# A change to a kernel

A Trainium2 kernel in Tile. Each change is traced through the code before it is run; then its result is given, and at the end why.

## The inputs

From the reference program:

~~~python
D_MODEL = 1024
BATCH = 1
SEQ = 256
DEPTH = 1
CHUNK = 64
Q_BLOCK = 2 * CHUNK
HEAD_DIM = 64
CONV_CH = 256
CONV_W = 3
SB_HEADS = 6
FOX_HEADS = 6
SB_DIM = SB_HEADS * HEAD_DIM
FOX_DIM = FOX_HEADS * HEAD_DIM
D_MIX = CONV_CH + SB_DIM + FOX_DIM
D_IN = 3 * CONV_CH + 3 * SB_DIM + 3 * FOX_DIM + FOX_HEADS
N_MOD = 6
N_EXPERTS = 32
TOP_K = 4
D_EXPERT = D_MODEL
SWIGLU_ALPHA = 1.702
SWIGLU_LIMIT = 7.0
EPS = 1e-6
kernel_name = 'hybrid_conv_stickbreak_fox_moe_adaln'
_drawn_inputs = setup_inputs
def setup_inputs(seed: int = 0) -> dict:
    key = jax.random.key(seed)
    ks = jax.random.split(key, 24)
    nrm = jax.random.normal
    f32 = jnp.float32
    L, D, E = DEPTH, D_MODEL, N_EXPERTS
    return {
        'x': nrm(ks[0], (BATCH, SEQ, D), f32),
        'c': nrm(ks[1], (BATCH, D), f32),
        'norm1_g': 1.0 + 0.05 * nrm(ks[2], (L, D), f32),
        'w_ada': 0.5 * D ** -0.5 * nrm(ks[3], (L, D, N_MOD * D), f32),
        'b_ada': 0.02 * nrm(ks[4], (L, N_MOD * D), f32),
        'w_in': D ** -0.5 * nrm(ks[5], (L, D, D_IN), f32),
        'conv_w': CONV_W ** -0.5 * nrm(ks[6], (L, CONV_W, CONV_CH), f32),
        'sb_q_g': 1.0 + 0.05 * nrm(ks[7], (L, HEAD_DIM), f32),
        'sb_k_g': 1.0 + 0.05 * nrm(ks[8], (L, HEAD_DIM), f32),
        'fox_q_g': 1.0 + 0.05 * nrm(ks[9], (L, HEAD_DIM), f32),
        'fox_k_g': 1.0 + 0.05 * nrm(ks[10], (L, HEAD_DIM), f32),
        'fox_f_b': 2.0 + 0.5 * nrm(ks[11], (L, FOX_HEADS), f32),
        'out_norm_g': 1.0 + 0.05 * nrm(ks[12], (L, D_MIX), f32),
        'w_out': D_MIX ** -0.5 * nrm(ks[13], (L, D_MIX, D), f32),
        'norm2_g': 1.0 + 0.05 * nrm(ks[14], (L, D), f32),
        'router_w': D ** -0.5 * nrm(ks[15], (L, D, E), f32),
        'router_b': 0.01 * nrm(ks[16], (L, E), f32),
        'w_mlp1': D ** -0.5 * nrm(ks[17], (L, E, D, 2 * D_EXPERT), f32),
        'b_mlp1': 0.01 * nrm(ks[18], (L, E, 2 * D_EXPERT), f32),
        'w_mlp2': D_EXPERT ** -0.5 * nrm(ks[19], (L, E, D_EXPERT, D), f32),
        'b_mlp2': 0.01 * nrm(ks[20], (L, E, D), f32),
    }
def setup_inputs(seed=0):
    import zlib
    import numpy as np
    out = dict(_drawn_inputs(seed))
    spreads = {}
    factors = {'sb_q_g': 5.896,
     'sb_k_g': 6.644,
     'fox_q_g': 6.262,
     'fox_k_g': 5.046,
     'router_b': 3.484,
     'b_mlp1': 28.214,
     'b_mlp2': 34.867}
    for name, (base, spread) in spreads.items():
        noise = np.random.default_rng([zlib.crc32(name.encode()), seed]).standard_normal(out[name].shape)
        drawn = base * np.exp(spread * noise) if base else spread * noise
        out[name] = __import__('jax').numpy.asarray(drawn.astype(out[name].dtype))
    for name, factor in factors.items():
        out[name] = (out[name] * factor).astype(out[name].dtype)
    return out
~~~

## The kernel

This version passes the check below.

~~~python
import itertools
from contextlib import ExitStack, contextmanager, nullcontext
import concourse.bass as bass
import concourse.tile as tile
from concourse import mybir
from concourse.masks import make_identity
from concourse._compat import with_exitstack
F32 = mybir.dt.float32
F32R = mybir.dt.float32r
I32 = mybir.dt.int32
U32 = mybir.dt.uint32
AF = mybir.ActivationFunctionType
ALU = mybir.AluOpType
AX = mybir.AxisListType
PSUM = bass.MemoryType.PSUM
P = 128
D = 1024
KD = D // P
S = 256
NT = S // P
NE = 32
TOPK = 4
HD = 64
EPS = 1e-6
BIG = -1.0e30
BIGGEST = 3.4e38
CH = 2048
KINDS = {"l": 7, "h": 8, "x": 2, "c": 3}
RING = "lhhllccchlhhhxhhlllx"
CAP = 64
MORE = ((64, 32), (96, 64), (160, 64), (224, 32))
C_C, C_N1, C_N2, C_ON, C_CW, C_G = 0, 8, 16, 24, 32, 38
C_FB, C_RB, C_BC = 42, 48, 80
NP1 = 128
def bcast(ap, n):
    return ap.rearrange("p (a o) -> p a o", o=1).to_broadcast([ap.shape[0], ap.shape[1], n])
@with_exitstack
def trunk(ctx: ExitStack, tc: tile.TileContext, x_d, p1_d, p2_d, be_d, ada_d, win_d, wout_d, w1_d, w2_d, out_d):
    nc = tc.nc
    const = ctx.enter_context(tc.tile_pool(name="const", bufs=1))
    ring = ctx.enter_context(tc.tile_pool(name="ring", bufs=2))
    tmp = ctx.enter_context(tc.tile_pool(name="tmp", bufs=2))
    sm = ctx.enter_context(tc.tile_pool(name="sm", bufs=2))
    psA = ctx.enter_context(tc.tile_pool(name="psA", bufs=2, space=PSUM))
    psB = ctx.enter_context(tc.tile_pool(name="psB", bufs=2, space=PSUM))
    def big(kind, name):
        return ring.tile([P, CH], F32, tag=kind, bufs=KINDS[kind], name=name)
    def t2k(name, dtype=F32):
        return tmp.tile([P, 512], dtype, tag="t2", name=name)
    def t4o(name):
        return tmp.tile([P, 1024], F32, tag="o", bufs=1, name=name)
    def t1k(name, tag="aT"):
        return sm.tile([P, 256], F32, tag=tag, name=name)
    def pa(name):
        return psA.tile([P, 2, 512], F32, tag="A", name=name)
    def pj(name):
        return psB.tile([P, 512], F32, tag="J", name=name)
    def pb(name):
        return psB.tile([P, 512], F32, tag="B", name=name)
    last = []
    def mm(out, lhsT, rhs, start, stop):
        last[:] = [nc.tensor.matmul(out, lhsT, rhs, start=start, stop=stop, skip_group_check=True).ins]
    def turn(out, in_):
        last[:] = [nc.tensor.transpose(out, in_, ident).ins]
    def queue(*stages):
        for stage in stages:
            with tc.issue_after(last[0]) if last else nullcontext():
                stage()
    def mm3(out, lhsT, rhs, start, stop):
        for i, j in ((0, 0), (0, 1), (1, 0)):
            mm(out, lhsT[i].bitcast(F32R), rhs[j].bitcast(F32R), start and i + j == 0, stop and i == 1)
    def load(src, name, p=P, kind="l"):
        t = big(kind, name)[0:p, 0:src.shape[1]]
        nc.sync.dma_start(t, src)
        return t
    def split(t, name):
        hi, lo = big("h", f"{name}h"), big("h", f"{name}l")
        for i in range(2):
            cs = slice(i * CH // 2, (i + 1) * CH // 2)
            nc.scalar.copy(hi[:, cs].bitcast(F32R), t[:, cs])
            nc.vector.tensor_tensor(lo[:, cs].bitcast(F32R), t[:, cs], hi[:, cs], op=ALU.subtract)
        return hi, lo
    def view(pair, pattern, **kw):
        return tuple(t.rearrange(pattern, **kw) for t in pair)
    nc.scalar.preload_act_table_set("natural_log_exp_and_others")
    p1 = sm.tile([P, NP1], F32, tag="ox", name="p1")
    nc.scalar.dma_start(p1, p1_d)
    xr = const.tile([P, NT, D], F32, name="xr")
    nc.sync.dma_start(xr, x_d.rearrange("(t p) d -> p t d", p=P))
    fw, rw = t1k("fw"), t1k("rw")
    ident = const.tile([P, P], F32, name="ident")
    make_identity(nc, ident)
    one = const.tile([P, 1], F32, name="one")
    nc.vector.memset(one, 1.0)
    masks = big("c", "masks").rearrange("p (n c) -> p n c", c=P)
    nones, LT, NGE, zero, BD = (masks[:, i, :] for i in range(5))
    ONGT = masks[:, 5:7, :]
    NSB = masks[:, 7:10, :]
    NFX = masks[:, 10:13, :]
    ones = ONGT[:, 0, :]
    nc.vector.memset(ones, 1.0)
    nc.vector.memset(nones, -1.0)
    nc.vector.memset(zero, 0.0)
    def keep(out, src, fill, sign, op):
        nc.gpsimd.affine_select(out=out, in_=src, compare_op=op, fill=fill, base=0,
                                pattern=[[-sign, P]], channel_multiplier=sign)
    LE = sm.tile([P, P], F32, tag="ox", name="LE")
    keep(LE, ones, 0.0, -1, ALU.is_ge)
    keep(LT, ones, 0.0, -1, ALU.is_gt)
    keep(NGE, nones, 0.0, 1, ALU.is_ge)
    keep(ONGT[:, 1, :], ones, 0.0, 1, ALU.is_gt)
    GT = ONGT[:, 1, :]
    for t, sign, op in ((NSB, -1, ALU.is_gt), (NFX, 1, ALU.is_ge)):
        nc.vector.memset(t[:, 1, :], 0.0)
        for b in (0, 2):
            keep(t[:, b, :], zero, BIG, sign, op)
    nc.vector.memset(BD, 0.0)
    nc.vector.memset(BD[0:64, 0:64], 1.0)
    nc.vector.memset(BD[64:128, 64:128], 1.0)
    SELE = const.tile([P, NE], F32, name="SELE")
    for j in range(4):
        r = slice(32 * j, 32 * j + 32)
        nc.vector.tensor_copy(SELE[r, :], ident[r, r])
    SEL6 = SELE[:, 0:6]
    slots = const.tile([P, CAP + 32], F32, name="slots")
    iote = const.tile([P, NE], F32, name="iote")
    for t, base in ((slots, 1), (iote, 0)):
        n = t.shape[1]
        ints = t2k(f"iota{base}", I32)[:, 0:n]
        nc.gpsimd.iota(ints, pattern=[[1, n]], base=base, channel_multiplier=0)
        nc.vector.tensor_copy(t, ints)
    quarter = const.tile([P, 4], F32, name="quarter")
    nc.vector.memset(quarter, 0.0)
    for j in range(4):
        nc.vector.memset(quarter[32 * j:32 * j + 32, j:j + 1], 1.0)
    epsc = const.tile([P, 1], F32, name="epsc")
    nc.vector.memset(epsc, EPS)
    def rsqrt_mean(out, in_, n):
        nc.scalar.activation(out, in_, AF.Ln, scale=1.0 / n, bias=epsc)
        nc.scalar.activation(out, out, AF.Exp, scale=-0.5)
    hT2 = tuple(big("c", f"hT{i}").rearrange("p (k s) -> p k s", k=KD) for i in "hl")
    xn = big("x", "xn").rearrange("p (t d) -> p t d", t=NT)
    hT = big("x", "hT").rearrange("p (k s) -> p k s", k=KD)
    qkSB = big("x", "qkSB")
    v = big("x", "v").rearrange("p (t n) -> p t n", t=NT)
    ada, win, wout = {}, {}, {}
    order = "a0 a4 w0 a1 w6 a5 a2 a6 a3 a7 p0 w1 p1 w2 w3 w7 a8 a12 w4 a16 a9 w8 w5 a17 a10 a13 a11 w9 a14 a18 w10 a20 a15 w11 a19 a22 a23 a21 o1 o2 o3"
    for name in order.split():
        kind, c = name[0], int(name[1:])
        if kind == "p":
            nc.sync.dma_start((fw, rw)[c], p2_d[c])
        else:
            tiles, src = {"a": (ada, ada_d), "w": (win, win_d), "o": (wout, wout_d)}[kind]
            tiles[c] = load(src[c], name)
    b2 = const.tile([P, 256], F32, name="b2")
    nc.sync.dma_start(b2, be_d[:, 1024:1280])
    b1 = const.tile([P, 1024], F32, name="b1")
    b1_in = load(be_d[:, 0:1024], "b1in")
    SEL2 = const.tile([P, 64], F32, name="SEL2")
    for r in (slice(0, 64), slice(64, 128)):
        nc.vector.tensor_copy(SEL2[r, :].bitcast(F32R), ident[r, r])
    sel2 = SEL2.rearrange("p (q e) -> p q e", q=2)
    def split_biases():
        low = slice(64, 128)
        nc.scalar.copy(b1.bitcast(F32R), b1_in)
        nc.vector.tensor_tensor(b1[low, :].bitcast(F32R), b1_in[low, :], b1[low, :], op=ALU.subtract)
    silu = const.tile([P, KD], F32, name="silu")
    nc.scalar.activation(silu, p1[:, C_C:C_C + KD], AF.Exp, scale=-1.0)
    nc.vector.tensor_scalar(silu, silu, 1.0, None, op0=ALU.add)
    nc.vector.reciprocal(silu, silu)
    nc.vector.tensor_mul(silu, silu, p1[:, C_C:C_C + KD])
    silu_row = t4o("silurow")
    ps = pa("silurow").rearrange("p b n -> p (b n)")
    for k in range(KD):
        mm(ps[:, k * P:(k + 1) * P], silu[:, k:k + 1].to_broadcast([P, P]), ident, True, True)
    nc.scalar.copy(silu_row[:, 0:512], ps[:, 0:512])
    nc.vector.tensor_copy(silu_row[:, 512:D], ps[:, 512:D])
    mods = const.tile([P, 6, KD], F32, name="mods")
    bada = p1[:, C_BC:C_BC + 48].rearrange("p (m k) -> p m k", m=6)
    def mod(m, c):
        w = ada[4 * m + c].rearrange("p (i k) -> p i k", i=2)
        for i in range(2):
            k = 2 * c + i
            nc.vector.scalar_tensor_tensor(w[:, i], w[:, i], 1.0, silu_row, op0=ALU.mult, op1=ALU.mult,
                                           accum_out=mods[:, m, k:k + 1])
    def biased(m, n, c):
        cs = slice(2 * c, 2 * c + 2)
        nc.vector.tensor_tensor(mods[:, m:m + n, cs], mods[:, m:m + n, cs], bada[:, m:m + n, cs], op=ALU.add)
    def shift_scale(m, c, gain):
        biased(m, 2, c)
        cs = slice(2 * c, 2 * c + 2)
        nc.vector.scalar_tensor_tensor(mods[:, m + 1, cs], mods[:, m + 1, cs], 1.0, p1[:, gain + 2 * c:gain + 2 * c + 2],
                                       op0=ALU.add, op1=ALU.mult)
    def on_rows(ps, m, c):
        for i in range(2):
            mm(ps[:, i * P:(i + 1) * P], mods[:, m, 2 * c + i:2 * c + i + 1].to_broadcast([P, P]), ident, True, True)
    xn2 = const.tile([P, NT, D], F32, name="xn2")
    scratch = itertools.cycle((xn2[:, 0, :], xn2[:, 1, :]))
    for t in range(NT):
        ss = sm.tile([P, 1], F32, tag="ss", name=f"n1ss{t}")
        nc.scalar.activation(xn2[:, t, :], xr[:, t, :], AF.Square, accum_out=ss)
        rsqrt_mean(ss, ss, D)
        nc.vector.tensor_scalar(xn[:, t, :], xr[:, t, :], ss, None, op0=ALU.mult)
    t1, s1 = mods[:, 0, :], mods[:, 1, :]
    turned1 = {}
    def turn1(c):
        turned1[c] = pb(f"hTps{c}").rearrange("p (k s) -> p k s", k=2)
        for i in range(2):
            for t in range(NT):
                k = 2 * c + i
                turn(turned1[c][:, i, t * P:(t + 1) * P], xn[:, t, k * P:(k + 1) * P])
    def ada1(c):
        for m in range(2):
            mod(m, c)
        shift_scale(0, c, C_N1)
    def modulated1(c):
        for i in range(2):
            k = 2 * c + i
            tr = turned1[c][:, i, :]
            nc.vector.tensor_scalar(hT[:, k, :], tr, s1[:, k:k + 1], t1[:, k:k + 1], op0=ALU.mult, op1=ALU.add)
            nc.scalar.copy(hT2[0][:, k, :].bitcast(F32R), hT[:, k, :])
            nc.vector.tensor_tensor(hT2[1][:, k, :].bitcast(F32R), hT[:, k, :], hT2[0][:, k, :], op=ALU.subtract)
    gains = const.tile([P, 4], F32, name="gains")
    nc.vector.tensor_copy(gains, p1[:, C_G:C_G + 4])
    for j in (0, 2):
        nc.vector.tensor_scalar(gains[:, j:j + 1], p1[:, C_G + j:C_G + j + 1], HD ** -0.5, None, op0=ALU.mult)
    class Proj:
        def __init__(self, c, ps=None):
            self.c, self.ps = c, pj(f"pr{c}") if ps is None else ps
            self.w = view(split(win[c], f"win{c}"), "p (k n) -> p k n", k=KD)
            self.k = 0
        def steps(self, n=KD):
            a, b = (hT2, self.w) if 6 <= self.c <= 8 else (self.w, hT2)
            for k in range(self.k, self.k + n):
                for j in range(2):
                    mm3(self.ps[:, j * S:(j + 1) * S], [x[:, k, j * P:(j + 1) * P] for x in a], [x[:, k, :] for x in b],
                        k == 0 and j == 0, k == KD - 1)
            self.k += n
            return self.ps
    def proj(c):
        return Proj(c).steps()
    def v_cols(ps, c):
        at = (c - 6) * S
        nc.scalar.copy(v[:, :, at:at + S], ps.rearrange("p (t n) -> p t n", t=NT))
    def qk_norm(ps, i):
        sq = t2k(f"qksq{i}")
        nc.scalar.activation(sq, ps, AF.Square)
        ps2 = pb(f"qkss{i}")
        mm(ps2, BD, sq, True, True)
        rsqrt_mean(sq, ps2, HD)
        mixer, pair = i // 3, i % 3
        for j in range(2):
            nc.vector.scalar_tensor_tensor(qk[mixer][:, 2 * pair + j, :], ps[:, j * S:(j + 1) * S],
                                           gains[:, 2 * mixer + j:2 * mixer + j + 1],
                                           sq[:, j * S:(j + 1) * S], op0=ALU.mult, op1=ALU.mult)
    def two(t):
        return t[:, 0:768].rearrange("p (h s) -> p h s", h=2), t[:, 1024:1792].rearrange("p (h s) -> p h s", h=2)
    def sb_scores(pair):
        q, k = qk[0][:, 2 * pair, :], qk[0][:, 2 * pair + 1, :]
        ps = pa(f"sb{pair}")
        for blk in range(2):
            for j in range(2):
                r = slice(64 * j, 64 * j + 64)
                if blk == 0:
                    mm(ps[:, j, 0:256], k[r, 0:P], q[r, :], True, False)
                else:
                    mm(ps[:, j, 256:384], k[r, P:S], q[r, P:S], False, True)
        z = ps[:, :, 0:384]
        e, r = two(big("h", f"sbt{pair}"))
        nc.scalar.activation(e, z, AF.Abs)
        nc.scalar.activation(e, e, AF.Exp, scale=-1.0)
        nc.scalar.activation(e, e, AF.Ln, bias=1.0)
        nc.vector.scalar_tensor_tensor(r, z, 0.0, e, op0=ALU.max, op1=ALU.add)
        for b in (0, 2):
            blk_ = r[:, :, b * P:(b + 1) * P]
            nc.vector.tensor_mul(blk_, blk_, LT.rearrange("p (o s) -> p o s", o=1).to_broadcast([P, 2, P]))
        return ps, e, r
    def sb_weights(ps, e, r):
        for j in range(2):
            mm(ps[:, j, 0:384], NGE, r[:, j, :], False, False)
            mm(ps[:, j, P:S], nones, r[:, j, 256:384], False, True)
        for j in range(2):
            nc.vector.tensor_tensor(e[:, j, :], ps[:, j, 0:384], NSB.rearrange("p b s -> p (b s)"), op=ALU.add)
        nc.scalar.activation(e, e, AF.Exp)
        return e
    def values(w, chunk):
        ps = pb(f"pv{chunk}")
        head = 2 * (chunk - 2)
        for t in range(NT):
            for j in range(2):
                o = ps[64 * j:64 * j + 64, 0:256] if t == 0 else ps[64 * j:64 * j + 64, P:S]
                rhs = w[:, j, 0:256] if t == 0 else w[:, j, 256:384]
                mm(o, v[:, t, (head + j) * HD:(head + j + 1) * HD], rhs, t == 0, t == 1)
        sq = next(scratch)
        nc.scalar.copy(sq[:, 512:512 + S], ps[:, 0:S])
        nc.scalar.activation(sq[:, 0:S], sq[:, 512:512 + S], AF.Square)
        return sq
    def head_norm(sq, chunk):
        ps = pb(f"hnps{chunk}")
        mm(ps[:, 0:S], BD, sq[:, 0:S], True, True)
        rsqrt_mean(sq[:, 256:256 + S], ps[:, 0:S], HD)
        nc.vector.scalar_tensor_tensor(yT[:, chunk, :], sq[:, 512:512 + S], p1[:, C_ON + chunk:C_ON + chunk + 1],
                                       sq[:, 256:256 + S], op0=ALU.mult, op1=ALU.mult)
    logf = const.tile([P, NT, 6], F32, name="logf")
    def forget_gate():
        ps = pb("flog")
        for h in range(2):
            for j in range(4):
                k = 2 * j + h
                mm(ps[32 * j:32 * j + 32, :S], fw[:, 32 * k:32 * k + 32], hT[:, k, :], h == 0, h == 1)
        part = sm.tile([P, 256], F32, tag="part", name="flogp")
        nc.scalar.copy(part, ps[:, :S])
        ps = pb("flogt")
        for t in range(NT):
            mm(ps[:, 8 * t:8 * t + 6], part[:, t * P:(t + 1) * P], SEL6, True, True)
        f = sm.tile([P, NT, 6], F32, tag="f", name="f")
        g = sm.tile([P, NT, 6], F32, tag="f", name="g")
        nc.vector.tensor_tensor(f, ps[:, 0:16].rearrange("p (t n) -> p t n", t=NT)[:, :, 0:6],
                                p1[:, C_FB:C_FB + 6].rearrange("p (o n) -> p o n", o=1).to_broadcast([P, NT, 6]),
                                op=ALU.add)
        nc.scalar.activation(g, f, AF.Abs)
        nc.scalar.activation(g, g, AF.Exp, scale=-1.0)
        nc.scalar.activation(g, g, AF.Ln, bias=1.0)
        nc.vector.scalar_tensor_tensor(logf, f, 0.0, g, op0=ALU.min, op1=ALU.subtract)
    def fox_scores(pair):
        q, k = qk[1][:, 2 * pair, :], qk[1][:, 2 * pair + 1, :]
        tt = big("h", f"fxt{pair}")
        fa = tt[:, 0:512].rearrange("p (j t s) -> p j t s", j=2, t=2)
        w = tt[:, 1024:1792].rearrange("p (h s) -> p h s", h=2)
        for j in range(2):
            for t in range(NT):
                nc.scalar.activation(fa[:, j, t, :], LE, AF.Copy, scale=logf[:, t, 2 * pair + j:2 * pair + j + 1])
        ps = pa(f"fx{pair}")
        for blk in range(2):
            for j in range(2):
                r = slice(64 * j, 64 * j + 64)
                if blk == 0:
                    mm(ps[:, j, 0:P], q[r, 0:P], k[r, 0:P], True, False)
                else:
                    mm(ps[:, j, P:384], q[r, P:S], k[r, :], False, False)
        for j in range(2):
            h = 2 * pair + j
            mm(ps[:, j, 0:P], fa[:, j, 0, :], GT, False, False)
            mm(ps[:, j, P:S], logf[:, 0, h:h + 1].to_broadcast([P, P]), GT, False, False)
            mm(ps[:, j, P:384], fa[:, j, 1, :], ONGT.rearrange("p b s -> p (b s)"), False, True)
        st = sm.tile([P, 2, 3, 2], F32, tag="st", name=f"st{pair}")
        for j in range(2):
            nc.vector.tensor_tensor(w[:, j, :], ps[:, j, 0:384], NFX.rearrange("p b s -> p (b s)"), op=ALU.add)
            for b, cols in ((0, slice(0, P)), (1, slice(P, 384))):
                nc.vector.tensor_reduce(st[:, j, 0, b:b + 1], w[:, j, cols], axis=AX.X, op=ALU.max)
            nc.vector.tensor_scalar(st[:, j, 0, :], st[:, j, 0, :], -1.0, None, op0=ALU.mult)
            for b, cols in ((0, slice(0, P)), (1, slice(P, 384))):
                nc.scalar.activation(w[:, j, cols], w[:, j, cols], AF.Exp, bias=st[:, j, 0, b:b + 1],
                                     accum_out=st[:, j, 1, b:b + 1])
            nc.vector.reciprocal(st[:, j, 2, :], st[:, j, 1, :])
            for b, cols in ((0, slice(0, P)), (1, slice(P, 384))):
                nc.scalar.activation(w[:, j, cols], w[:, j, cols], AF.Copy, scale=st[:, j, 2, b:b + 1])
        return tt, w
    def fox_weights(tt, w, pair):
        ps = pa(f"fxT{pair}")
        wT = tt[:, 0:768].rearrange("p (h s) -> p h s", h=2)
        for j in range(2):
            for b in range(3):
                turn(ps[:, j, b * P:(b + 1) * P], w[:, j, b * P:(b + 1) * P])
        nc.scalar.copy(wT, ps[:, :, 0:384])
        return wT
    def conv_taps(ps, b):
        tt = next(scratch)
        nc.scalar.copy(tt[:, 0:S], ps[:, 0:S])
        vp = tt[:, 256:256 + S + 2]
        nc.vector.memset(vp[:, 0:2], 0.0)
        nc.vector.tensor_mul(vp[:, 2:], tt[:, 0:S], ps[:, S:2 * S])
        cw = p1[:, C_CW + 3 * b:C_CW + 3 * b + 3]
        y = sm.tile([P, S], F32, tag="part", name=f"cy{b}")
        nc.vector.tensor_scalar(y, vp[:, 0:S], cw[:, 0:1], None, op0=ALU.mult)
        nc.vector.scalar_tensor_tensor(y, vp[:, 1:S + 1], cw[:, 1:2], y, op0=ALU.mult, op1=ALU.add)
        nc.vector.scalar_tensor_tensor(y, vp[:, 2:S + 2], cw[:, 2:3], y, op0=ALU.mult, op1=ALU.add)
        return y
    def conv_out(ps, y, b):
        sq = next(scratch)
        nc.vector.tensor_mul(sq[:, 512:512 + S], y, ps[:, b * S:(b + 1) * S])
        nc.scalar.activation(sq[:, 0:S], sq[:, 512:512 + S], AF.Square)
        return sq
    g1 = sm.tile([P, D], F32, tag="xg", bufs=1, name="g1")
    g2 = const.tile([P, 512], F32, name="g2")
    t2, s2 = mods[:, 3, :], mods[:, 4, :]
    def gate_row(m, c):
        ps = pb(f"row{m}{c}")[:, 0:256]
        on_rows(ps, m, c)
        if m == 2:
            nc.scalar.copy(g1[:, 256 * c:256 * c + 256], ps)
        else:
            r = slice(0, 64) if c < 2 else slice(64, 128)
            nc.scalar.copy(g2[r, 256 * (c % 2):256 * (c % 2) + 256], ps[r, :])
            r = slice(32 * c, 32 * c + 32)
            nc.gpsimd.tensor_tensor(b2[r, :], b2[r, :], g2[r, 256 * (c % 2):256 * (c % 2) + 256], op=ALU.mult)
    def gate_cols(m, c):
        mod(m, c)
        biased(m, 1, c)
    ops = {}
    def out_proj(t, ks, first=False, last=False, ns=(0, 1)):
        if t not in ops:
            ops[t] = pa(f"op{t}")
        ps = ops[t]
        for i, k in enumerate(ks):
            for n in ns:
                mm(ps[:, n, :], yT[:, k, t * P:(t + 1) * P], wout[k // 2][:, k % 2 * D + n * 512:k % 2 * D + (n + 1) * 512],
                   first and i == 0, last and i == len(ks) - 1)
    two_ps = pa("pr17")
    early = {}
    def begin(c, ps=None):
        early[c] = Proj(c, ps)
    def steps(c, n=KD):
        early[c].steps(n - early[c].k)
    queue(lambda: turn1(0),
          lambda: ada1(0),
          lambda: begin(0),
          lambda: turn1(1),
          lambda: modulated1(0),
          lambda: ada1(1),
          lambda: modulated1(1),
          lambda: begin(6),
          lambda: steps(0, 4),
          lambda: turn1(2),
          lambda: ada1(2),
          lambda: turn1(3),
          lambda: steps(6, 4),
          lambda: modulated1(2),
          lambda: ada1(3),
          lambda: steps(0, 6),
          lambda: modulated1(3),
          lambda: steps(6, 6),
          lambda: begin(1, two_ps[:, 0, :]),
          lambda: steps(1, 6),
          lambda: steps(0),
          lambda: steps(6),
          lambda: steps(1),
          lambda: begin(7, two_ps[:, 1, :]),
          lambda: steps(7))
    qk = [t.rearrange("p (i s) -> p i s", s=S) for t in (qkSB, big("h", "qkFX"))]
    yT = big("h", "yT").rearrange("p (k s) -> p k s", k=KD)
    for t in (qk[1], yT):
        nc.vector.tensor_copy(t[:, 0, 0:1], one)
    forget_gate()
    qk_norm(early[0].ps, 0)
    v_cols(early[6].ps, 6)
    qk_norm(early[1].ps, 1)
    v_cols(early[7].ps, 7)
    wout[0] = load(wout_d[0], "o0", kind="x")
    a2 = proj(2)
    s0 = sb_scores(0)
    gate_cols(2, 0)
    mod(3, 0)
    a3 = proj(3)
    s1_ = sb_scores(1)
    qk_norm(a2, 2)
    gate_row(2, 0)
    gate_cols(2, 1)
    w0 = sb_weights(*s0)
    mod(4, 0)
    a4 = proj(4)
    qk_norm(a3, 3)
    d0 = values(w0, 2)
    gate_row(2, 1)
    gate_cols(2, 2)
    shift_scale(3, 0, C_N2)
    w1 = sb_weights(*s1_)
    s2_ = sb_scores(2)
    mod(3, 1)
    a5 = proj(5)
    head_norm(d0, 2)
    qk_norm(a4, 4)
    d1 = values(w1, 3)
    f0 = fox_scores(0)
    gate_row(2, 2)
    gate_cols(2, 3)
    w2 = sb_weights(*s2_)
    mod(4, 1)
    split_biases()
    a8 = proj(8)
    head_norm(d1, 3)
    qk_norm(a5, 5)
    v_cols(a8, 8)
    d2 = values(w2, 4)
    gate_row(2, 3)
    shift_scale(3, 1, C_N2)
    f1 = fox_scores(1)
    x0 = fox_weights(*f0, 0)
    mod(3, 2)
    a9 = proj(9)
    head_norm(d2, 4)
    d3 = values(x0, 5)
    y0 = conv_taps(a9, 0)
    f2 = fox_scores(2)
    x1 = fox_weights(*f1, 1)
    mod(4, 2)
    gate_cols(5, 0)
    a10 = proj(10)
    head_norm(d3, 5)
    d4 = values(x1, 6)
    y1 = conv_taps(a10, 1)
    shift_scale(3, 2, C_N2)
    gate_cols(5, 1)
    x2 = fox_weights(*f2, 2)
    mod(3, 3)
    a11 = proj(11)
    head_norm(d4, 6)
    d5 = values(x2, 7)
    gate_cols(5, 2)
    d6 = conv_out(a11, y0, 0)
    mod(4, 3)
    out_proj(0, (2, 3), first=True)
    head_norm(d5, 7)
    head_norm(d6, 0)
    gate_cols(5, 3)
    d7 = conv_out(a11, y1, 1)
    out_proj(0, (4, 5))
    head_norm(d7, 1)
    shift_scale(3, 3, C_N2)
    out_proj(0, (6, 7, 0, 1), last=True)
    weight = const.tile([P, NT, NE], F32, name="gate")
    ss2 = const.tile([P, NT, 2], F32, name="ss2")
    def residual(t, n):
        cs = slice(512 * n, 512 * n + 512)
        y = t2k(f"n2j{t}{n}")
        nc.vector.tensor_mul(y, ops[t][:, n, :], g1[:, cs])
        nc.vector.tensor_add(xr[:, t, cs], xr[:, t, cs], y)
        nc.scalar.activation(y, xr[:, t, cs], AF.Square, accum_out=ss2[:, t, n:n + 1])
    rstd2 = const.tile([P, NT], F32, name="rstd2")
    def norm2(t):
        r = rstd2[:, t:t + 1]
        nc.vector.tensor_add(r, ss2[:, t, 0:1], ss2[:, t, 1:2])
        rsqrt_mean(r, r, D)
        nc.scalar.activation(xn2[:, t, 0:512], xr[:, t, 0:512], AF.Copy, scale=r)
        nc.vector.tensor_scalar(xn2[:, t, 512:D], xr[:, t, 512:D], r, None, op0=ALU.mult)
    h2T = {}
    def turned2(t, bs=range(2)):
        if t not in h2T:
            h2T[t] = (sm.tile([P, D], F32, tag="xg", bufs=1, name="h2T") if t else t4o("h2T0")).rearrange("p (k s) -> p k s", k=KD)
        for b in bs:
            ps = pb(f"h2ps{t}{b}")
            for i in range(4):
                k = 4 * b + i
                turn(ps[:, i * P:(i + 1) * P], xr[:, t, k * P:(k + 1) * P])
            o = h2T[t][:, 4 * b:4 * b + 4, :]
            ps = ps.rearrange("p (k s) -> p k s", k=4)
            if b:
                nc.vector.tensor_copy(o, ps)
            else:
                nc.scalar.copy(o, ps)
    logits = {}
    lg, mask, ex, top, rs = [], [], [], [], []
    def router_tiles():
        all_ = t4o("router")
        at = 0
        for out, n in ((lg, NE), (mask, NE), (ex, NE), (top, 8), (rs, 3)):
            for t in range(NT):
                out.append(all_[:, at:at + n])
                at += n
    def logit(t):
        ps = pb(f"lg{t}")
        for h in range(2):
            for j in range(4):
                k = 4 * h + j
                mm(ps[32 * j:32 * j + 32, 0:P], rw[:, NE * k:NE * (k + 1)], h2T[t][:, k, :], h == 0, h == 1)
        part = sm.tile([P, 256], F32, tag="part", name=f"lgp{t}")
        nc.scalar.copy(part[:, 0:P], ps[:, 0:P])
        logits[t] = part
    def route(t):
        ps = pb(f"lgt{t}")
        mm(ps[:, 0:NE], logits[t][:, 0:P], SELE, True, True)
        nc.vector.scalar_tensor_tensor(lg[t], ps[:, 0:NE], rstd2[:, t:t + 1], rc, op0=ALU.mult, op1=ALU.add)
        nc.vector.max(top[t], lg[t])
        nc.vector.tensor_scalar(rs[t][:, 0:1], top[t][:, 0:1], -1.0, None, op0=ALU.mult)
        nc.vector.memset(top[t][:, TOPK:8], -BIGGEST)
        nc.vector.match_replace(mask[t], top[t], lg[t], BIGGEST)
        nc.vector.tensor_tensor(mask[t], mask[t], lg[t], op=ALU.not_equal)
    def gates(t):
        nc.scalar.activation(ex[t], lg[t], AF.Exp, bias=rs[t][:, 0:1])
        nc.vector.scalar_tensor_tensor(weight[:, t, :], ex[t], 1.0, mask[t], op0=ALU.mult, op1=ALU.mult,
                                       accum_out=rs[t][:, 1:2])
        nc.vector.reciprocal(rs[t][:, 2:3], rs[t][:, 1:2])
        nc.vector.tensor_scalar(weight[:, t, :], weight[:, t, :], rs[t][:, 2:3], None, op0=ALU.mult)
    rc = const.tile([P, NE], F32, name="rc")
    rwk = rw.rearrange("p (k n) -> p k n", k=KD)
    part = t1k("rcp", "part")
    nc.vector.tensor_tensor(part.rearrange("p (k n) -> p k n", k=KD), rwk, bcast(t2, NE), op=ALU.mult)
    nc.vector.tensor_reduce(rc, part.rearrange("p (k n) -> p n k", k=KD), axis=AX.X, op=ALU.add)
    ps = pb("rc")
    mm(ps[:, 0:NE], one.to_broadcast([P, P]), rc, True, True)
    nc.vector.tensor_tensor(rc, ps[:, 0:NE], p1[:, C_RB:C_RB + NE], op=ALU.add)
    nc.vector.tensor_tensor(rwk, rwk, bcast(s2, NE), op=ALU.mult)
    for n in range(2):
        residual(0, n)
    pos = const.tile([P, NT, NE], F32, name="pos")
    def place(t):
        ps = pb(f"pos{t}")[:, 0:NE]
        if t:
            mm(ps, one.to_broadcast([P, P]), mask[0], True, False)
        mm(ps, LE, mask[t], t == 0, True)
        nc.vector.tensor_tensor(pos[:, t, :], ps, mask[t], op=ALU.mult)
    def onehot(oh, base, m, es, pos):
        at = slots[:, base:base + m].rearrange("p (o c) -> p o c", o=1).to_broadcast([P, len(es), m])
        nc.vector.tensor_tensor(oh, at, bcast(pos[:, es[0]:es[0] + len(es)], m), op=ALU.is_equal)
    def gather(ps, oh, t, w, ks=range(KD)):
        for k in ks:
            mm(ps[k * w // 512][:, k * w % 512:k * w % 512 + w], xn2[:, t, k * P:(k + 1) * P], oh.rearrange("p e c -> p (e c)"),
               t == 0 and k * w % 512 == 0, t == NT - 1)
    def modulated2(xg, ps, w):
        for k in (0, 4, 1, 5, 2, 6, 3, 7):
            o = xg[:, k].rearrange("p e c -> p (e c)")
            x = ps[k * w // 512][:, k * w % 512:k * w % 512 + w]
            if k > 3:
                nc.vector.tensor_scalar(o, x, s2[:, k:k + 1], t2[:, k:k + 1],
                                        op0=ALU.mult, op1=ALU.add)
            else:
                nc.scalar.activation(o, x, AF.Identity, scale=s2[:, k:k + 1], bias=t2[:, k:k + 1])
    def slots_first(sc, og, name):
        ps = pb(f"og{name}")
        for t in range(NT):
            turn(ps[:, t * P:(t + 1) * P], og[:, t].rearrange("p e c -> p (e c)"))
        nc.scalar.copy(sc, ps[:, 0:S])
    ready, rows = {}, {}
    class Prepare:
        def __init__(self, e):
            self.e = e
            self.oh = sm.tile([P, NT, 2, CAP], F32, tag="part", name=f"oh{e}")
            if e:
                ps = pa(f"xg{e}")
                self.ps = [ps[:, b, :] for b in range(2)]
            else:
                self.ps = [pj(f"xg0_{b}") for b in range(2)]
        def half(self, t, ks=range(KD)):
            if 0 in ks:
                onehot(self.oh[:, t], 0, CAP, [self.e, self.e + 1], pos[:, t])
            gather(self.ps, self.oh[:, t], t, 2 * CAP, ks)
        def rest(self):
            e = self.e
            xg = sm.tile([P, KD, 2, CAP], F32, tag="xg", bufs=1, name=f"xg{e}")
            modulated2(xg, self.ps, 2 * CAP)
            og = sm.tile([P, NT, 2, CAP], F32, tag="part", name=f"og{e}")
            ox = sm.tile([P, NT, 2, 32], F32, tag="ox", name=f"ox{e}")
            sc = sm.tile([P, S], F32, tag="sc", name=f"sc{e}")
            for t in range(NT):
                if e == 0:
                    gates(t)
                onehot(ox[:, t], CAP, 32, [e, e + 1], pos[:, t])
                nc.vector.tensor_tensor(og[:, t], self.oh[:, t], bcast(weight[:, t, e:e + 2], CAP), op=ALU.mult)
            slots_first(sc, og, e)
            pick = sm.tile([P, 2, P], F32, tag="pick", name=f"pick{e}")
            for i in range(2):
                nc.gpsimd.tensor_copy(pick[:, i].rearrange("p (q m) -> p q m", q=2).bitcast(F32R),
                                      sel2[:, :, e + i:e + i + 1].to_broadcast([P, 2, CAP]))
            rows[e // 2] = pick
            for i in range(2):
                ready[e + i] = xg[:, :, i, :], sc, ox[:, :, i, :]
    def prepare(e):
        p = Prepare(e)
        for t in range(NT):
            p.half(t)
        p.rest()
    def hint(e):
        tc.mark_branch_hint_location(f"few{e}", "LikelyTaken", [mybir.EngineType.PE])
    out_proj(1, range(KD), True, True, (0,))
    turned2(0)
    norm2(0)
    residual(1, 0)
    out_proj(1, range(0, 4), True, False, (1,))
    logit(0)
    router_tiles()
    route(0)
    out_proj(1, range(4, KD), False, True, (1,))
    with tc.issue_after(last[0]):
        hint(0)
    residual(1, 1)
    p0 = Prepare(0)
    cnt = const.tile([1, NE], I32, name="cnt")
    def counts():
        ps = pb("cnt")
        for t in range(NT):
            mm(ps[0:1, 0:NE], one, mask[t], t == 0, t == NT - 1)
        nc.vector.tensor_copy(cnt, ps[0:1, 0:NE])
    queue(lambda: place(0),
          lambda: gate_row(5, 0),
          lambda: turned2(1, [0]),
          lambda: gate_row(5, 1),
          lambda: turned2(1, [1]),
          lambda: norm2(1),
          lambda: p0.half(0, range(0, 4)),
          lambda: logit(1),
          lambda: p0.half(0, range(4, 6)),
          lambda: route(1),
          lambda: p0.half(0, range(6, 8)),
          lambda: place(1),
          counts,
          lambda: p0.half(1))
    p0.rest()
    w1s, w2s = {}, {}
    todo = [(e, i) for e in range(NE) for i in range(12)]
    def prefetch(n):
        for _ in range(min(n, len(todo))):
            e, i = todo.pop(0)
            t = big(RING[(12 * e + i) % len(RING)], f"we{e}_{i}")
            src = w1_d[e, i] if i < 8 else w2_d[e, i - 8]
            n = 1 if todo else 2
            for c in range(n):
                cs = slice(c * CH // n, (c + 1) * CH // n)
                nc.sync.dma_start(t[:, cs], src[:, cs])
            (w1s if i < 8 else w2s).setdefault(e, []).append(t)
    prefetch(len(RING))
    def biases(u, e, G, m):
        n = 512 * m // P
        c = P // m // 2
        b = b1[:, 512 * G:512 * G + 512]
        if c == 1:
            mm(u, rows[e // 2][:, e % 2].bitcast(F32R), b.bitcast(F32R), True, False)
        else:
            b = b.rearrange("p (s c n) -> p c s n", s=2, c=c)
            for q in range(2 * c):
                mm(u[m * q:m * q + m, 0:2 * n].rearrange("p (s n) -> p s n", s=2),
                   sel2[:, q // c, e:e + 1].to_broadcast([P, m]), b[:, q % c], True, False)
    def first(u, e, G, xg, m, name, a=None):
        n = 512 * m // P
        c = P // m // 2
        out = [u[m * q:m * q + m, 0:2 * n].rearrange("p (s n) -> p s n", s=2) for q in range(P // m)]
        biases(u, e, G, m)
        for k in range(KD):
            w = w1s[e][4 * G + k // 2][:, k % 2 * D:(k % 2 + 1) * D].rearrange("p (h s c n) -> p h c s n", h=2, s=2, c=c)
            for q, o in enumerate(out):
                mm(o, xg[:, k], w[:, q // c, q % c], False, k == KD - 1)
        t = t2k(f"sw{name}")
        gl, sg = t[:, 0:n], t[:, n:2 * n]
        if a is None:
            a = t1k(f"a{name}", "partp")
        ln = a[:, 0:n]
        nc.vector.tensor_scalar(gl, u[:, 0:n], 7.0, None, op0=ALU.min)
        nc.scalar.activation(sg, gl, AF.Sigmoid, scale=1.702)
        nc.vector.tensor_scalar(ln, u[:, n:2 * n], 7.0, -7.0, op0=ALU.min, op1=ALU.max)
        nc.vector.scalar_tensor_tensor(ln, ln, 1.0, gl, op0=ALU.add, op1=ALU.mult)
        nc.vector.tensor_mul(ln, ln, sg)
        return ln
    def turned(ln, m, aT, name):
        n = 512 * m // P
        ps = pb(f"aT{name}")
        for j in range(n // P):
            turn(ps[:, j * P:(j + 1) * P], ln[:, j * P:(j + 1) * P])
        nc.scalar.copy(aT.rearrange("p j s -> p (j s)"), ps[:, 0:n])
    def second(ps, e, G, aT, m, between=None):
        n = D * m // P
        jobs = []
        k = 4 * G
        for q in range(P // m):
            for j in range(n // 2 // P):
                jobs.append((aT[:, j, m * q:m * q + m], w2s[e][k // 2][:, k % 2 * D:(k % 2 + 1) * D]))
                k += 1
        def products(i):
            lhsT, w = jobs[i]
            for q in range(P // m):
                mm(ps[m * q:m * q + m, 0:n], lhsT, w[:, q * n:(q + 1) * n], G == 0 and i == 0, G == 1 and i == len(jobs) - 1)
        half = len(jobs) // 2
        for i in range(half):
            products(i)
        if between:
            queue(between)
        with tc.issue_after(last[0]) if between else nullcontext():
            for i in range(half, len(jobs)):
                products(i)
    def second_biases(ys):
        for j in range(4):
            g = t1k(f"gate{j}", "part")
            nc.vector.tensor_scalar(g, gateT, quarter[:, j:j + 1], None, op0=ALU.mult)
            for t in range(NT):
                mm(ys[t][:, j // 2, j % 2 * 256:j % 2 * 256 + 256], g[:, t * P:(t + 1) * P], b2, j % 2 == 0, False)
    def scatter(o, sc, name, bias=False):
        ys = [pa(f"y{name}_{t}") for t in range(NT)]
        if bias:
            second_biases(ys)
        for t, y in enumerate(ys):
            for h in range(2):
                mm(y[:, h, :], sc[:, t * P:(t + 1) * P], o[:, h * 512:h * 512 + 512], not bias, True)
            nc.vector.tensor_add(xr[:, t, :], xr[:, t, :], y.rearrange("p h m -> p (h m)"))
    def gather32(xg, oh, name):
        ps = pb(f"xg{name}")[:, 0:256]
        for t in range(NT):
            x = xn2[:, t, :].rearrange("p (k q i) -> p q k i", k=KD, q=4)
            for q in range(4):
                mm(ps[32 * q:32 * q + 32, :].rearrange("p (k i) -> p k i", k=KD), oh[:, t], x[:, q], t == 0, t == 1)
        nc.vector.transpose(xg.rearrange("p k c -> p (k c)"), ps)
        nc.vector.tensor_tensor(xg, xg, bcast(s2, 32), op=ALU.mult)
        nc.vector.tensor_tensor(xg, xg, bcast(t2, 32), op=ALU.add)
    def more(e, a, aT, base, m):
        name = f"{e}_{base}"
        n, c = D * m // P, P // m
        xg = t2k(f"xg{name}")[:, 0:KD * m].rearrange("p (k c) -> p k c", k=KD)
        og, sc = (t1k(f"{x}{name}", "part") for x in ("og", "sc"))
        og = og.rearrange("p (t e c) -> p t e c", t=NT, e=c)
        if base == CAP:
            oh = ready[e][2]
        else:
            oh = a[:, 0:NT * m].rearrange("p (t e c) -> p t e c", t=NT, e=1)
            past = sm.tile([P, NT, 1], F32, tag="past", bufs=1, name=f"past{name}")
            nc.vector.tensor_scalar(past, pos[:, :, e:e + 1], float(base), None, op0=ALU.subtract)
            for t in range(NT):
                onehot(oh[:, t], 0, m, [0], past[:, t])
            oh = oh[:, :, 0, :]
        if m == 32:
            gather32(xg, oh, name)
        else:
            ps = pa(f"xg{name}")
            ps = [ps[:, b, :] for b in range(2)]
            for t in range(NT):
                gather(ps, oh[:, t].rearrange("p (e c) -> p e c", e=1), t, m)
            modulated2(xg.rearrange("p k (e c) -> p k e c", e=1), ps, m)
        for t in range(NT):
            nc.vector.tensor_scalar(og[:, t], oh[:, t:t + 1, :].to_broadcast([P, c, m]), weight[:, t, e:e + 1], None, op0=ALU.mult)
        slots_first(sc, og, name)
        us = pa(f"u{name}")
        ps = pa(f"o{name}")[:, 0, :]
        half = [slice(n // 2 * G % 256, n // 2 * G % 256 + n // 2) for G in range(2)]
        def inner_columns(G):
            first(us[:, G, :], e, G, xg, m, f"{name}_{G}", a[:, half[G]])
        def result(G):
            x = aT[:, half[G]].rearrange("p (j s) -> p j s", s=P)
            turned(a[:, half[G]], m, x, f"{name}_{G}")
            second(ps, e, G, x, m)
        inner_columns(0)
        if m == 32:
            inner_columns(1)
            result(0)
        else:
            result(0)
            inner_columns(1)
        result(1)
        o = t2k(f"o{name}")[:, 0:n]
        if c == 2:
            nc.vector.tensor_mul(o, ps[:, 0:n], g2)
        else:
            for q in range(c):
                r = slice(m * q, m * q + m)
                nc.vector.tensor_mul(o[r, :], ps[r, 0:n], g2[r, q % 2 * n:q % 2 * n + n])
        for t in range(NT):
            for i in range(c // 2):
                y = pa(f"y{name}_{t}{i}")
                for h in range(2):
                    r = slice(m * (2 * i + h), m * (2 * i + h) + m)
                    mm(y[:, h, 0:n], sc[r, t * P:(t + 1) * P], o[r, :], True, True)
                x = xr[:, t, 2 * i * n:2 * (i + 1) * n].rearrange("p (h n) -> p h n", h=2)
                nc.vector.tensor_add(x, x, y[:, :, 0:n])
    def if_more(n_e, e, a, aT, blocks=MORE):
        with tc.If(n_e > blocks[0][0], label=f"few{e}") if blocks is MORE else tc.If(n_e > blocks[0][0]):
            more(e, a, aT, *blocks[0])
            if blocks[1:]:
                if_more(n_e, e, a, aT, blocks[1:])
    @contextmanager
    def behind_branch():
        traced = nc.cur_bb.bb.instructions
        n, branch = len(traced), traced[-1].name
        yield
        for i in traced[n:]:
            if i.engine == mybir.EngineType.PE:
                tc.add_manual_dep(i, branch, mybir.DependencyInfo(mybir.DependencyClass.NoSync, mybir.DependencyReason.DATA))
    gateT = const.tile([P, S], F32, name="gateT")
    def turned_gates():
        ps = pb("gateT")[:, 0:S]
        for t in range(NT):
            rep = sm.tile([P, 4, NE], F32, tag="part", name=f"gate4_{t}")
            nc.vector.tensor_copy(rep, weight[:, t, :].rearrange("p (o n) -> p o n", o=1).to_broadcast([P, 4, NE]))
            turn(ps[:, t * P:(t + 1) * P], rep.rearrange("p j n -> p (j n)"))
        nc.scalar.copy(gateT, ps)
    def tokens(e):
        traced = nc.cur_bb.bb.instructions
        n = len(traced)
        value = nc.values_load(cnt[0:1, e:e + 1], min_val=0, max_val=S)
        return value, next(i for i in traced[n:] if i.engine == mybir.EngineType.PE)
    late = None
    n_next, _ = tokens(0)
    for e in range(NE):
        if e:
            prefetch(4)
        xg, sc, _ = ready[e]
        aT = [t1k(f"aT{e}_{G}").rearrange("p (j s) -> p j s", j=2) for G in range(2)]
        n_e = n_next
        if_more(n_e, e, t1k(f"am{e}", "partp"), t1k(f"aTm{e}"))
        with behind_branch():
            if e + 1 < NE:
                hint(e + 1)
            a = first(pj(f"u{e}_0"), e, 0, xg, CAP, f"{e}_0")
        if late:
            scatter(*late, e == 2)
        turned(a, CAP, aT[0], f"{e}_0")
        a = first(pj(f"u{e}_1"), e, 1, xg, CAP, f"{e}_1")
        if e + 1 < NE:
            n_next, read = tokens(e + 1)
        if e == 0:
            gate_row(5, 2)
            gate_row(5, 3)
            turned_gates()
        if e % 2 and e + 1 < NE:
            prepare(e + 1)
        ps = pj(f"o{e}")
        with tc.issue_after(read):
            second(ps, e, 0, aT[0], CAP, lambda: turned(a, CAP, aT[1], f"{e}_1"))
        prefetch(8)
        second(ps, e, 1, aT[1], CAP)
        if e % 2 == 0:
            o = t4o(f"o{e}")
        for h in range(2):
            r = slice(64 * h, 64 * h + 64)
            nc.vector.tensor_mul(o[64 * (e % 2):64 * (e % 2) + 64, 512 * h:512 * h + 512], ps[r, :], g2[r, :])
        late = (o, sc, str(e)) if e % 2 else None
        del w1s[e], w2s[e]
    o, sc, _ = late
    ys = [pa(f"y{t}") for t in range(NT)]
    for h in range(2):
        cs = slice(512 * h, 512 * h + 512)
        for t in range(NT):
            mm(ys[t][:, h, :], sc[:, t * P:(t + 1) * P], o[:, cs], True, True)
            nc.vector.tensor_add(xr[:, t, cs], xr[:, t, cs], ys[t][:, h, :])
            (nc.sync, nc.scalar)[t].dma_start(out_d[t * P:(t + 1) * P, cs], xr[:, t, cs])
def _layout(inp):
    import numpy as np
    f = {k: np.asarray(v) for k, v in inp.items()}
    def cols(v, n=P):
        return v.reshape(-1, n).T
    def rows(v, n):
        return np.broadcast_to(v.reshape(1, -1), (P, n))
    w_in = f["w_in"][0]
    twice = lambda v: np.concatenate([v, v]).reshape(P, 1)
    fw = np.concatenate([w_in[:, 3072:], np.zeros((D, 26), np.float32)], axis=1)
    fw = fw.reshape(KD, P, 32).transpose(1, 0, 2).reshape(P, KD * 32)
    p1 = np.concatenate([
        cols(f["c"][0]), cols(f["norm1_g"][0]), cols(f["norm2_g"][0]), cols(f["out_norm_g"][0]),
        f["conv_w"][0].reshape(3, 2, P).transpose(2, 1, 0).reshape(P, 6),
        twice(f["sb_q_g"][0]), twice(f["sb_k_g"][0]), twice(f["fox_q_g"][0]), twice(f["fox_k_g"][0]),
        rows(f["fox_f_b"][0], 6), rows(f["router_b"][0], NE),
        cols(f["b_ada"][0]),
    ], axis=1)
    b1 = f["b_mlp1"][0].reshape(NE, 2, 2, 256, 2).transpose(2, 0, 1, 4, 3).reshape(2 * NE, 1024)
    be = np.concatenate([np.concatenate([b1, b1]), f["b_mlp2"][0].reshape(NE, 4, 256).transpose(1, 0, 2).reshape(4 * NE, 256)], axis=1)
    rw = f["router_w"][0].reshape(KD, P, NE).transpose(1, 0, 2).reshape(P, KD * NE)
    w1 = f["w_mlp1"][0].reshape(NE, KD // 2, 2, P, 2, 2, 256, 2)
    w1 = w1.transpose(0, 4, 1, 3, 2, 5, 7, 6).reshape(NE, 8, P, CH)
    pick = []
    for m in range(2):
        q0 = 768 + m * 1152
        for pr in range(3):
            pick += [(q0 + 128 * pr, 128), (q0 + 384 + 128 * pr, 128)]
    pick += [(768 + 768, 384), (1920 + 768, 384)]
    pick += [(256, 128), (512, 128), (384, 128), (640, 128), (0, 256)]
    win = np.concatenate([w_in[:, a:a + n] for a, n in pick], axis=1)
    def blocks(w, n):
        return w.reshape(KD, P, -1, n).transpose(2, 1, 0, 3).reshape(-1, P, KD * n)
    return {
        "x": f["x"][0], "p1": p1, "p2": np.stack([fw, rw]), "be": be,
        "ada": f["w_ada"][0].reshape(D, 24, 2, P).transpose(1, 3, 2, 0).reshape(24, P, CH), "win": blocks(win, 256),
        "wout": f["w_out"][0].reshape(4, 2, P, D).transpose(0, 2, 1, 3).reshape(4, P, CH),
        "w1": w1,
        "w2": f["w_mlp2"][0].reshape(NE, 4, 2, P, D).transpose(0, 1, 3, 2, 4).reshape(NE, 4, P, CH),
    }
def kernel(**inputs):
    import numpy as np
    import concourse.bacc as bacc
    from concourse.bass_utils import run_bass_kernel_spmd
    arrays = {f"in_{k}": np.ascontiguousarray(v) for k, v in _layout(inputs).items()}
    nc = bacc.Bacc("TRN2", target_bir_lowering=False, num_devices=1, dynamic_dma_scratch_size=1024)
    args = [nc.dram_tensor(k, v.shape, mybir.dt.from_np(v.dtype), kind="ExternalInput").ap() for k, v in arrays.items()]
    args.append(nc.dram_tensor("out", (S, D), F32, kind="ExternalOutput").ap())
    with tile.TileContext(nc) as tc:
        trunk(tc, *args)
    r = run_bass_kernel_spmd(nc, [arrays], core_ids=[0])
    return r.results[0]["out"].reshape(1, S, D)
~~~

## The check

Each version is built for the chip and then run in the instruction-level simulator with its race detector on. The run must end, and the outputs must be finite and agree with the reference within bounds. A version can fail by a data race, a semaphore race, a deadlock, NaN or inf, wrong values, a read of memory that it has not written, or a refusal by the build. The simulator fills memory that was never written with NaN and refuses most reads of bytes that still belong to an earlier tile. Tile gives a tile its slot at its first write; tiles of one tag take their slots in the order in which the code first writes them, while other ready work may be reordered; a deadlock over slots is found when the kernel is built.

## Change 1, to the kernel above

~~~diff
--- before.py
+++ after.py
@@ -620,7 +620,7 @@
         for t in range(NT):
             turn(ps[:, t * P:(t + 1) * P], og[:, t].rearrange("p e c -> p (e c)"))
         nc.scalar.copy(sc, ps[:, 0:S])
-    ready, rows = {}, {}
+    ready, rows, last_sc = {}, {}, []
     class Prepare:
         def __init__(self, e):
             self.e = e
@@ -647,6 +647,13 @@
                 onehot(ox[:, t], CAP, 32, [e, e + 1], pos[:, t])
                 nc.vector.tensor_tensor(og[:, t], self.oh[:, t], bcast(weight[:, t, e:e + 2], CAP), op=ALU.mult)
             slots_first(sc, og, e)
+            if e == NE - 2:
+                og = sm.tile([P, NT, 2, CAP], F32, tag="part", name="oglast")
+                for t in range(NT):
+                    nc.vector.tensor_scalar(og[:, t], self.oh[:, t, 1:2, :].to_broadcast([P, 2, CAP]),
+                                            weight[:, t, e + 1:e + 2], None, op0=ALU.mult)
+                last_sc.append(sm.tile([P, S], F32, tag="sc", name="sclast"))
+                slots_first(last_sc[0], og, "last")
             pick = sm.tile([P, 2, P], F32, tag="pick", name=f"pick{e}")
             for i in range(2):
                 nc.gpsimd.tensor_copy(pick[:, i].rearrange("p (q m) -> p q m", q=2).bitcast(F32R),
@@ -771,13 +778,13 @@
             nc.vector.tensor_scalar(g, gateT, quarter[:, j:j + 1], None, op0=ALU.mult)
             for t in range(NT):
                 mm(ys[t][:, j // 2, j % 2 * 256:j % 2 * 256 + 256], g[:, t * P:(t + 1) * P], b2, j % 2 == 0, False)
-    def scatter(o, sc, name, bias=False):
+    def scatter(o, sc, name, bias=False, p=P):
         ys = [pa(f"y{name}_{t}") for t in range(NT)]
         if bias:
             second_biases(ys)
         for t, y in enumerate(ys):
             for h in range(2):
-                mm(y[:, h, :], sc[:, t * P:(t + 1) * P], o[:, h * 512:h * 512 + 512], not bias, True)
+                mm(y[:, h, :], sc[0:p, t * P:(t + 1) * P], o[0:p, h * 512:h * 512 + 512], not bias, True)
             nc.vector.tensor_add(xr[:, t, :], xr[:, t, :], y.rearrange("p h m -> p (h m)"))
     def gather32(xg, oh, name):
         ps = pb(f"xg{name}")[:, 0:256]
@@ -886,7 +893,7 @@
                 hint(e + 1)
             a = first(pj(f"u{e}_0"), e, 0, xg, CAP, f"{e}_0")
         if late:
-            scatter(*late, e == 2)
+            scatter(*late, e == 2, CAP if e == NE - 1 else P)
         turned(a, CAP, aT[0], f"{e}_0")
         a = first(pj(f"u{e}_1"), e, 1, xg, CAP, f"{e}_1")
         if e + 1 < NE:
@@ -897,26 +904,41 @@
             turned_gates()
         if e % 2 and e + 1 < NE:
             prepare(e + 1)
+        if e == NE - 1:
+            y0, y1 = pa("y0"), pa("y1")
+            ys = {(0, 0): y0[:, 0, :], (0, 1): y1[:, 0, :], (1, 1): y0[:, 1, :]}
+            for t, h in ys:
+                mm(ys[t, h], ident, xr[:, t, 512 * h:512 * h + 512], True, False)
         ps = pj(f"o{e}")
         with tc.issue_after(read):
             second(ps, e, 0, aT[0], CAP, lambda: turned(a, CAP, aT[1], f"{e}_1"))
         prefetch(8)
         second(ps, e, 1, aT[1], CAP)
+        if e == NE - 1:
+            break
         if e % 2 == 0:
             o = t4o(f"o{e}")
         for h in range(2):
             r = slice(64 * h, 64 * h + 64)
             nc.vector.tensor_mul(o[64 * (e % 2):64 * (e % 2) + 64, 512 * h:512 * h + 512], ps[r, :], g2[r, :])
-        late = (o, sc, str(e)) if e % 2 else None
+        late = (o, sc, str(e)) if e % 2 or e == NE - 2 else None
         del w1s[e], w2s[e]
-    o, sc, _ = late
-    ys = [pa(f"y{t}") for t in range(NT)]
-    for h in range(2):
+    o = t2k("olast")
+    nc.vector.tensor_mul(o, ps, g2)
+    ys[1, 0] = pb("y10")
+    for t, h in ys:
+        r = slice(64 * h, 64 * h + 64)
+        mm(ys[t, h], last_sc[0][r, t * P:(t + 1) * P], o[r, :], (t, h) == (1, 0), True)
+    for t, h in ys:
         cs = slice(512 * h, 512 * h + 512)
-        for t in range(NT):
-            mm(ys[t][:, h, :], sc[:, t * P:(t + 1) * P], o[:, cs], True, True)
-            nc.vector.tensor_add(xr[:, t, cs], xr[:, t, cs], ys[t][:, h, :])
-            (nc.sync, nc.scalar)[t].dma_start(out_d[t * P:(t + 1) * P, cs], xr[:, t, cs])
+        x = xr[:, t, cs]
+        if (t, h) == (1, 0):
+            nc.vector.tensor_add(x, x, ys[t, h])
+        elif t == h:
+            nc.scalar.copy(x, ys[t, h])
+        else:
+            nc.vector.tensor_copy(x, ys[t, h])
+        (nc.scalar if t == h else nc.sync).dma_start(out_d[t * P:(t + 1) * P, cs], x)
 def _layout(inp):
     import numpy as np
     f = {k: np.asarray(v) for k, v in inp.items()}
~~~

### Trace

1. Hunks in order.
- H1: new list `last_sc`.
- H2: in `rest` for e = 30, a third "part" tile `oglast`, a new "sc" tile `sclast`, one more `slots_first` (PSUM tag B).
- H3: `scatter` takes `p` and contracts over partitions 0:p of `sc` and `o`.
- H4: the call at e = 31 passes p = 64.
- H5: at e = 31, tag-A tiles `y0`, `y1` are seeded with `xr` through `ident`; the loop breaks before the `o` write; `late` is also set at e = 30.
- H6: new tail: `olast` (tag t2), `y10` (tag B), four matmuls, four evacuations into `xr`, four output DMAs.

2. H2, tag "part", pool `sm`, bufs 2. `prepare(30)` runs in trip e = 29. Write order: `oh30`, `og30`, `oglast`. Can `oglast` get a slot while it reads `oh30`? `oh30` holds one slot until the last `tensor_scalar` of `oglast`. The other slot holds `og30`, whose last readers are the two `turn` calls in `slots_first(sc, og, e)`. Those need `og30` written, `ident` and a B tile; none needs `oglast`. So `og30` is released and `oglast` takes its slot. No cycle.

3. H2, values and operands. `self.oh[:, t, 1:2, :]` is the one-hot of expert 31, [128,1,64], broadcast to [128,2,64]; the scalar `weight[:, t, 31:32]` is a [128,1] fp32 pointer starting at partition 0, like the input. All SBUF, on VectorE, one tensor input. `gates` wrote `weight` at e = 0; `half` wrote `oh30` for both t. After the transposes `sclast[64h + c, 128t + s]` holds the gate of token (t, s) in slot c of expert 31, for h = 0 and h = 1. The copy `nc.scalar.copy(sc, ps[:, 0:S])` fills all 128 × 256 elements.

4. H2, tag "sc", bufs 2. Order: `sc26`, `sc28`, `sc30`, `sclast`. `sc30` takes the slot of `sc26`, last read by the scatter in trip 28. `sclast` needs the slot of `sc28`, which is read by `scatter(*late)` with `late` set at the end of trip 29 and executed in trip 30. The copy into `sclast` is traced in trip 29, the release of `sc28` depends on matmuls traced in trip 30. Does that release depend on the copy?

5. Chain behind the release of `sc28`. The scatter in trip 30 reads `o28`, whose rows 64:128 come from `ps = pj("o29")` after `second(ps, 29, 1, aT[1], CAP)`. `aT[1]` is written by `turned(a, CAP, aT[1], "29_1")`, which needs `pb("aT29_1")`. Tag B has 2 slots. Write order around it: `aT29_0`, `og30`, `oglast`, `aT29_1`. The PSUM tile `oglast` stays held while its copy waits for an "sc" slot. `og30` is released once the copy into `sc30` ends, so `aT29_1` gets that slot. Trip 29 alone can finish with one B slot.

6. Between trip 29 and the scatter stands `if_more(n_e, 30, ...)`, a `tc.If`. An `If` block is scheduled as a discrete unit, and instructions outside it are not interleaved with it. The ScalarE copy into `sclast` is traced before the block, the scatter after it. The block runs on ScalarE too (`nc.scalar.copy(sc, ...)`, the Sigmoid in `first`), so ScalarE must have issued the instructions traced before the branch. The copy cannot issue without the slot of `sc28`; the readers of `sc28` lie on TensorE after the branch. In the unchanged kernel the same tag never needs this: `sc30` waits for `sc26`, whose readers sit in trip 28, ahead of the write in trace order. The new tile is the third live "sc" tile across the branch of trip 30: `sc28` (read in trip 30), `sc30` (read in trip 31), `sclast` (read in the tail).

7. Could the copy be deferred past the branch? The printed lines do not show the scheduler moving an instruction across an `If`; deferring would also keep the B tile `oglast` live through the block. Inside `more(30, 64, 32)`, B tiles are `xg` (gather32), `og`, `aT..0`, `aT..1`, each released by its own evacuation, so one free slot would serve them. The cycle therefore rests on the block boundary: copy → branch → scatter → release of `sc28` → copy. With the block a discrete unit, three [128,256] tiles must hold two slots at that boundary.

8. H3/H4. At e = 30 only `o30[0:64, :]` is written (both h). `late = (o30, sc30, "30")`; trip 31 contracts over rows 0:64 of both, the slots of expert 30. Rows 64:128 of `o30` stay unread. Tag "o", bufs 1: `o30` follows `o28`, released by the scatter in trip 30, traced earlier than the write. `e == 2` still selects the bias, and trip 30 keeps p = 128. This part is sound.

9. H5. Tag A order in trip 31, after its `If` block: `y30_0`, `y30_1`, `y0`, `y1`. The scatter tiles are released by their `tensor_add`, which the seeds follow as readers of `xr`. `prepare` is not called at e = 31. The seeds go to `y0` bank 0, `y1` bank 0, `y0` bank 1, each `start=True` over a full bank of 128 × 512 fp32. The Trainium skill, "PSUM — Partial Sum Buffer", states that such a matmul clears the bits of its own bank only and sets them where it writes, so the later `start=False` matmuls add. `more(31)` was traced before the seeds, so `xr` is complete apart from expert 31's first 64 slots.

10. H6. `ps` = `o31` has rows 64q holding columns 512q:512q+512; `g2` has the same layout, [128,512]. `olast[64h:64h+64]` pairs with `sclast[64h:64h+64]`, equal start partitions. Dict order: (0,0) row tile 0 into `y0` bank 0, (0,1) row tile 64 into `y1` bank 0, (1,1) row tile 64 into `y0` bank 1, (1,0) row tile 0 into `y10`: four different banks. The seeds used all 128 rows and precede these in program order, which the Trainium skill, "TensorE: Matmul & The Clock Gate", gives for matmul start and end. (1,0) is unseeded with `start=True` and is added to `xr`; the other three overwrite `xr` with seed plus product. The four DMAs cover rows 0:256 × columns 0:1024 once each. ScalarE reads the two banks of `y0`, VectorE reads `y1` and `y10`, so no bank has two readers.

11. Space: no new tags, no larger tiles; PSUM stays at A 4 banks, J 2, B 2.

12. Weighing. Values, operands and banks of the tail hold (steps 8 to 10). The one fault is the "sc" tag: `sclast` is written before the `If` of trip 30, while `sc28` is freed only after it and `sc30` later still. This is independent of data and is met at build time, ahead of any simulation. The remaining doubt is whether the scheduler may defer the copy past the branch. The forecast is a deadlock over slots found by the build.

Verdict before the run: it deadlocks (chance of passing: 14 in 100).

### Result

The version deadlocked.

~~~text
DeadlockException: Deadlock detected!
Tile sclast_23447 (needed by I-23451, InstTensorCopy from kernel.py::622) is waiting for a slot of tag 'sc' of pool 'sm' (bufs=2); all of that tag's slots are held by sc28_21983, sc30_23435.
Tile xg30_64_23510 (needed by I-23506, BassTileConditionalBlock from kernel.py::857) is waiting for a slot of tag 'B' of pool 'psB' (bufs=2); only 1 of that tag's slots is held (by oglast_23448), but this control-flow block can't start until as many are free as its body uses.
Tile we31_8_24176 (needed by I-24177, InstDMACopy from kernel.py::715) is waiting for a slot of tag 'l' of pool 'ring' (bufs=7); all of that tag's slots are held by we30_0_22724, we30_3_22730, we30_4_22743, we30_9_23470, we31_4_23494, we31_5_23496, we31_6_23498.
Tile we31_9_24178 (needed by I-24179, InstDMACopy from kernel.py::715) is waiting for a slot of tag 'h' of pool 'ring' (bufs=8); all of that tag's slots are held by we30_10_23472, we30_11_23474, we30_1_22726, we30_2_22728, we30_8_23468, we31_0_23476, we31_2_23480, we31_3_23482.
If the tiles on a line above must be live at the same time, raise bufs= for their tag or give some of them another tag.
  line 990, in kernel: with tile.TileContext(nc) as tc:
~~~

## Trying a fix

Steps 4 and 6 found it: sclast_23447 waits at the copy from line 622, while sc28_21983 and sc30_23435 hold both 'sc' slots. A home outside that tag is one cure; gateT, [128, 256] fp32 and last read at e == 2, adds no space.

~~~diff
--- before.py
+++ after.py
@@ -653,5 +653,5 @@
                     nc.vector.tensor_scalar(og[:, t], self.oh[:, t, 1:2, :].to_broadcast([P, 2, CAP]),
                                             weight[:, t, e + 1:e + 2], None, op0=ALU.mult)
-                last_sc.append(sm.tile([P, S], F32, tag="sc", name="sclast"))
+                last_sc.append(gateT)
                 slots_first(last_sc[0], og, "last")
             pick = sm.tile([P, 2, P], F32, tag="pick", name=f"pick{e}")
~~~

The last copy now needs no slot: gateT's readers in second_biases are traced in trip 2, before its rewrite in trip 29. Then oglast frees its B slot, so the block of trip 30 can start and the ring waits can clear. gateT is bound before prepare(30) runs, and Tile orders the rewrite behind the old reads. SBUF use stays the same. What remains is a fault in the seeded tail that the deadlock hid; its values and banks recount cleanly. Chance of passing: 88 in 100.

The patched version passed the check.

The run confirms that a destination outside tag "sc" ends the deadlock, and that the seeded tail passes; the patched version was not run on a chip. The patch cures the fault and gives up no overlap that the code shows, only `gateT`'s old contents, unread after `e == 2`. "Steps 4 and 6 found it" is too broad: step 6 closed the cycle through ScalarE, the message through a B slot.

## Why change 1 failed

The message gives the deciding rule: a control-flow block cannot start until as many slots of a tag are free as its body uses. While the copy into `sclast` waits for an "sc" slot, its PSUM source keeps one of the two B slots. The `tc.If` of trip 30 uses both, so it cannot start.

The "sc" slot that the copy waits for is freed by the scatter of trip 30. The message does not name that link. It follows from the order of tag A: the block's body writes tiles from `pa`, and the scatter's `ys` come after them in the code, so they are first written after them. The cycle is then copy, "sc" slot, scatter, block, B slot, copy. The "l" and "h" waits likely follow from expert 30 not starting.

Before the change, each `sc` tile took the slot of the one two pairs back, whose scatter is traced earlier, so no copy held a B slot across a block. The build emits no program.

On a chip. The build stops while the instructions are being ordered, so no program exists and nothing reaches a chip.

The trace in hindsight. The trace found the overfull tag but closed the cycle through the wrong link. Step 4 holds: three tiles against two slots, with one of them read only in trip 30.

Step 7 is false: "one free slot would serve them". The block waits with exactly one B slot free. Its conclusion that the cycle "rests on the block boundary" misses this link.

Step 6, "ScalarE must have issued the instructions traced before the branch", was a guess about the scheduler; the message names a B slot as the block's wait.

Step 12's doubt about deferring the copy past the branch is settled: the held B tile stops the block from starting. Its judgement that the tail holds agrees with the run of the patched version.

To carry over. When a change adds a tile to an existing tag in a loop with `tc.If` blocks, count that tag's live tiles at each block against `bufs`. If a write must wait for a slot freed after the block, check which tiles of any tag stay held meanwhile, such as the source of the write, since here the block starts only when as many B slots are free as its body uses.
